# A change to a kernel

A Trainium2 kernel in raw Bass. Each change is traced through the code before it is run; then its result is given, and at the end why.

## The inputs

From the reference program:

~~~python
D_MODEL = 1024
BATCH = 1
SEQ = 512
DEPTH = 2
CHUNK = 64
Q_BLOCK = 128
HEAD_DIM = 64
SB_HEADS = 8
SW_Q_HEADS = 8
SW_KV_HEADS = 2
SW_WINDOW = 128
SW_WINDOW_CHUNKS = SW_WINDOW // CHUNK
SB_W = SB_HEADS * HEAD_DIM
SW_Q_W = SW_Q_HEADS * HEAD_DIM
SW_KV_W = SW_KV_HEADS * HEAD_DIM
AB_IN = 3 * SB_W + SW_Q_W + 2 * SW_KV_W
AB_MIX = SB_W + SW_Q_W
HG_DK = 128
HG_HEADS = D_MODEL // HG_DK
HG_DV = D_MODEL // HG_HEADS
HG_KEY = HG_HEADS * HG_DK
HG_VAL = HG_HEADS * HG_DV
HG_IN = 2 * HG_KEY + 2 * HG_VAL
D_FF = 2816
CONV_W = 3
EPS = 1e-6
N_EVEN = (DEPTH + 1) // 2
N_ODD = DEPTH // 2
kernel_name = "chunk_causal_stickbreak_swa_hgrn2_hybrid"
_drawn_inputs = setup_inputs
def setup_inputs(seed: int = 0) -> dict:
    key = jax.random.key(seed)
    ks = jax.random.split(key, 24)
    f32 = jnp.float32
    def nrm(k, shape, scale):
        return jax.random.normal(k, shape, f32) * scale
    return {
        "x": nrm(ks[0], (BATCH, SEQ, D_MODEL), 1.0),
        "c": nrm(ks[1], (BATCH, D_MODEL), 1.0),
        "ada_w": nrm(ks[2], (DEPTH, D_MODEL, 6 * D_MODEL), 0.5 * D_MODEL ** -0.5),
        "ada_b": nrm(ks[3], (DEPTH, 6 * D_MODEL), 0.01),
        "norm_mix_g": 1.0 + nrm(ks[4], (DEPTH, D_MODEL), 0.02),
        "norm_ffn_g": 1.0 + nrm(ks[5], (DEPTH, D_MODEL), 0.02),
        "ab_w_in": nrm(ks[6], (N_EVEN, D_MODEL, AB_IN), D_MODEL ** -0.5),
        "ab_sinks": nrm(ks[7], (N_EVEN, SW_Q_HEADS), 0.5),
        "ab_w_out": nrm(ks[8], (N_EVEN, AB_MIX, D_MODEL), AB_MIX ** -0.5),
        "hg_w_in": nrm(ks[9], (N_ODD, D_MODEL, HG_IN), D_MODEL ** -0.5),
        "hg_lb_gamma": nrm(ks[10], (DEPTH, HG_KEY), 1.0),
        "hg_onorm_g": 1.0 + nrm(ks[11], (N_ODD, HG_DV), 0.02),
        "hg_w_out": nrm(ks[12], (N_ODD, HG_VAL, D_MODEL), HG_VAL ** -0.5),
        "ffn_w_gate": nrm(ks[13], (DEPTH, D_MODEL, D_FF), D_MODEL ** -0.5),
        "ffn_w_up": nrm(ks[14], (DEPTH, D_MODEL, D_FF), D_MODEL ** -0.5),
        "ffn_conv_w": nrm(ks[15], (DEPTH, CONV_W, D_FF), CONV_W ** -0.5),
        "ffn_conv_b": nrm(ks[16], (DEPTH, D_FF), 0.01),
        "ffn_w_down": nrm(ks[17], (DEPTH, D_FF, D_MODEL), D_FF ** -0.5),
        "final_g": 1.0 + nrm(ks[18], (D_MODEL,), 0.02),
    }
def setup_inputs(seed=0):
    import zlib
    import numpy as np
    out = dict(_drawn_inputs(seed))
    spreads = {}
    factors = {'ada_b': 3.217,
     'norm_mix_g': 6.092,
     'norm_ffn_g': 6.072,
     'ab_sinks': 8.0,
     'hg_onorm_g': 23.357,
     'ffn_conv_b': 8.0,
     'final_g': 8.262}
    for name, (base, spread) in spreads.items():
        noise = np.random.default_rng([zlib.crc32(name.encode()), seed]).standard_normal(out[name].shape)
        drawn = base * np.exp(spread * noise) if base else spread * noise
        out[name] = __import__('jax').numpy.asarray(drawn.astype(out[name].dtype))
    for name, factor in factors.items():
        out[name] = (out[name] * factor).astype(out[name].dtype)
    return out
~~~

## The kernel

This version passes the check below. Parts that the changes do not touch are left out, as marked.

~~~python
from contextlib import ExitStack
import concourse.bass as bass
import numpy as np
from concourse import mybir
F32 = mybir.dt.float32
F32R = mybir.dt.float32r
U32 = mybir.dt.uint32
ALU = mybir.AluOpType
ACT = mybir.ActivationFunctionType
AX = mybir.AxisListType
P = 128
SEQ = 512
D = 1024
DC = D // P
TB = SEQ // P
DEPTH = 2
HEAD = 64
SB_HEADS = 8
SW_HEADS = 8
SW_GROUP = 4
CHUNK = 64
HG_HEADS = 8
D_FF = 2816
FB = D_FF // P
EPS = 1e-6
NEG = -1e30
LOWEST = -3e38
BASE = 8
HALVES = (8, 16, 32, 64)
LEVELS = len(HALVES)
PACKED = 1
SCORE_COPIES = PACKED + 1
E_Q, E_K, E_TAIL, E_LEVEL = 0, 1, 2, 3
BELOW_ONE = 1.0 - 2.0 ** -24
CLAMP = 40.0
EXP_LN_SET = "natural_log_exp_and_others"
GELU_SET = "gelu_apprx_tanh_and_others"
MODS = 6
LAG = 2
KEEP_CLOCK = {1: 4, 2: 4, 3: 2}
LINE = 16
UNIT = 1024
SQ, SK, SV, WQ, WK, WV = 0, 4, 8, 12, 16, 17
QUAD = [SQ, SK, SV, WK]
STEPS0 = [
    ("Q", 0), ("A", 0), ("T", 0), ("u", SQ + 1), ("B", 0), ("u", SK + 1),
    ("A", 1), ("u", WV), ("B", 1), ("C", 1),
    ("A", 2), ("T", 4), ("u", SV + 1), ("B", 2), ("u", SQ + 2),
    ("A", 3), ("T", 1), ("u", SK + 2), ("B", 3), ("u", WQ), ("C", 3),
    ("A", 4), ("u", SV + 2), ("B", 4), ("T", 2), ("u", SQ + 3),
    ("A", 5), ("u", SK + 3), ("B", 5), ("u", WQ + 1), ("C", 5),
    ("A", 6), ("u", SV + 3), ("B", 6), ("T", 3), ("u", WQ + 2),
    ("A", 7), ("u", WQ + 3), ("B", 7), ("L", 0), ("L", 1), ("C", 7),
]
UNITS0 = QUAD + [b for kind, b in STEPS0 if kind == "u"]
HALVES0 = DC // 2
U_IN0 = 0
U_OUT0 = U_IN0 + len(UNITS0)
U_FFN0 = U_OUT0 + DC
U_DOWN0 = U_FFN0 + 2 * FB
U_IN1 = U_DOWN0 + FB
U_OUT1 = U_IN1 + 4 * HG_HEADS
U_FFN1 = U_OUT1 + DC
U_DOWN1 = U_FFN1 + 2 * FB
U_END = U_DOWN1 + FB
HALF = FB // 2
ADA_SLOTS = 3
MOD_IN_UNIT0 = {SQ + 3: 2}
MOD_FROM = 3
GAP_MODS = (4, 9, 10, 11)
QUADRANT = 32
ACC_SLOTS = 2
TURNED, FOLDS = 2, 3
HEAD_BLOCKS = [2, 3, 3, 2, 3, 3, 2, 0]
MISC = (
    ["small", "first0", "first1"]
    + [f"V{b}" if kind == "T" else f"mod{MOD_IN_UNIT0[b]}" for kind, b in STEPS0
       if kind == "T" or kind == "u" and b in MOD_IN_UNIT0]
    + ["mod3", "norm1", "mod5", "mod6", "mod7", "mod8", "norm2"]
    + [name for p in range(HG_HEADS)
       for name in [f"key{p}", f"kv{p}", f"osq{p}"]]
    + ["norm3", "fin"]
)
MISC_AT = {name: i for i, name in enumerate(MISC)}
PAIRS = [U_OUT0, U_FFN0, U_IN1, U_OUT1, U_FFN1]
BEHIND_PAIR = {u + 2: i + 1 for i, u in enumerate(PAIRS)}
HALF_UNIT = UNIT // 2
FREE_OUT0 = (len(UNITS0) - len(QUAD)) // 2
FREE0_FFN = [FREE_OUT0, FREE_OUT0 + FB]
FREE0_IN1 = FREE_OUT0 + FB
Z_OFF = [0, 512, 896, 1152]
Z_LEN = [SEQ - P * j for j in range(TB)]
Z_ALL = sum(Z_LEN)
LATER_FIRST = tuple(reversed(range(TB)))
def constant_tables():
    s = np.arange(P)[:, None]
    q = np.arange(P)[None, :]
    ident = np.eye(P)
    ones = np.ones((P, P))
    suffix = np.where(s >= q, -1.0, 0.0)
    strict = np.where(s < q, 0.0, NEG)
    bands = []
    for first in (-P, 0):
        gap = s // CHUNK - (q + first) // CHUNK
        bands.append(np.where((gap >= 0) & (gap < 2), -np.abs(s - (q + first)), NEG))
    tables = np.concatenate([ident, ones, suffix, -ones, strict] + bands * 2, axis=1)
    placed = (s <= q) & (s // BASE == q // BASE)
    for half in HALVES[PACKED:]:
        placed |= (s // (2 * half) == q // (2 * half)) & (s // half % 2 == 0) & (q // half % 2 == 1)
    levels = np.zeros((P, PACKED, 2 * P))
    n = np.arange(2 * P) % 64
    for j, half in enumerate(HALVES[:PACKED]):
        start = (n // half) * 2 * half
        levels[:, j, :] = (s >= start) & (s < start + half)
    levels = np.concatenate([placed, levels.reshape(P, -1)], axis=1)
    return tables.astype(np.float32), levels.astype(np.float32)
def trunk(nc, x, c, ada_w, ada_b, norm_mix_g, norm_ffn_g, ab_w_in, ab_sinks, ab_w_out, hg_w_in,
          hg_lb_gamma, hg_onorm_g, hg_w_out, ffn_w_gate, ffn_w_up, ffn_conv_w, ffn_conv_b,
          ffn_w_down, final_g, tables, level_masks, out):
    with ExitStack() as ctx:
        def sem(name):
            return ctx.enter_context(nc.semaphore(name))
        def sb(name, shape, dt=F32, scope=ctx):
            return scope.enter_context(nc.sbuf_tensor(name, shape, dt))
        def bank(name):
            return ctx.enter_context(nc.psum_tensor(name, [P, 512], F32))
        xT = sb("xT", [P, DC, SEQ])
        hT_hi = sb("hT_hi", [P, DC, SEQ], F32R)
        with ExitStack() as before:
            x_hat = sb("x_hat", [P, DC, SEQ], F32, before)
# ... lines 131 to 138 left out
        def folded(g):
            at = QUADRANT * (1 + g % 8)
            return ada_sum[:, FOLDS, at:at + QUADRANT]
        normed = sb("normed", [P, 2, SEQ + LINE])
        h32 = sb("h32", [P, 2, SEQ])
        square = sb("square", [P, 2, SEQ])
        sumsq = sb("sumsq", [P, SEQ])
        rstd = sb("rstd", [P, SEQ])
# ... lines 147 to 152 left out
        lower = sb("lower", [P, 3, DC])
        c_now = sb("c_now", [P, LINE])
        sb("stage_pad", [P, 2 * LINE])
        table2 = h32[:].rearrange("p a n -> p (a n)")[:, 0:7 * P]
        small_nat = rstd[:].rearrange("p (a n) -> p a n", a=4)
        with ExitStack() as s0:
# ... lines 159 to 169 left out
            x_unit = [ada_raw[:, 0, :], ada_raw[:, 1, :], ada_raw[:, 2, :], ada_sum[:, 3, :]]
            q_sb = sb("q_sb", [P, 4, SEQ], F32, s0)
            k_sb = sb("k_sb", [P, 4, SEQ], F32, s0)
            q_sw = sb("q_sw", [P, 4, SEQ], F32, s0)
# ... lines 174 to 207 left out
        fin_rstd = rstd
        k_odd = [h32[:, 0, :], h32[:, 1, :], square[:, 0, :], square[:, 1, :]]
        q_odd = [normed[:, 0, LINE:LINE + SEQ], normed[:, 1, LINE:LINE + SEQ], sumsq[:], rstd[:]]
        base_k, base_q = ada_raw[:, 2, 0:SEQ], ada_raw[:, 2, SEQ:2 * SEQ]
# ... lines 212 to 232 left out
        w_bufs = [weights, oT0[:, 5:8, :].rearrange("p a n -> p (a n)")]
        p_bufs = [q_sb[:].rearrange("p a n -> p (a n)"), soft_a, weights]
        pt_bufs = [k_sb[:].rearrange("p a n -> p (a n)"), pt_pair[:, 0, :], pt_pair[:, 1, :]]
        table_in = sem("table_in")
# ... lines 237 to 355 left out
        bias_col = small[:, 0, 0:96]
        c_col = c_now[:, 0:DC]
        mix_g = [small[:, 1, 8 + 8 * i:16 + 8 * i] for i in range(2)]
        ffn_g = [small[:, 1, 24 + 8 * i:32 + 8 * i] for i in range(2)]
# ... lines 360 to 363 left out
        def conv_col(layer, tap, f):
            return small[:, 2 + layer, bass.ds(f + tap * FB, 1)]
# ... lines 366 to 368 left out
        def rows_of(half):
            return slice(HEAD * half, HEAD * half + HEAD)
        def sb_operands(b, half):
            hp = b // 2
            k, q = (k_sb[:, hp, :], q_sb[:, hp, :]) if half == b % 2 else (k_flip[hp], q_flip[hp % 2])
            return k[rows_of(half), :], q[rows_of(half), :]
        def sw_queries(h):
            return q_odd[h // 2] if h % 2 else q_sw[:, h // 2, :]
        def window_block(b, s):
            z = pairs[s][b // 2]
            lo, n = ((0, P), (P, 2 * P), (0, 2 * P), (2 * P, 2 * P))[b]
            at = (0, P, 3 * P, 5 * P)[b]
            return z, lo, at, n
        def level_views(j):
            half = HALVES[j]
            v = cum[:].rearrange("p (b two r) -> p b two r", two=2, r=half)
            e = level_e[:, E_LEVEL + j, :].rearrange("p (b two r) -> p b two r", two=2, r=half)
            mid = v[:, :, 0, half - 1:half].to_broadcast([P, SEQ // (2 * half), half])
            return v[:, :, 0, :], v[:, :, 1, :], mid, e[:, :, 0, :], e[:, :, 1, :]
        def halves(tile, j):
            v = tile.rearrange("p (b two r) -> p b two r", two=2, r=HALVES[j])
            return v[:, :, 0, :], v[:, :, 1, :]
# ... lines 391 to 393 left out
            def slot_free(u):
                sp.wait_ge(lo_done, u - 1 - len(QUAD))
            def load(slot, dst_shape, src):
                a, b = dst_shape
                sp.dma_start(w_raw[:, slot, :].rearrange("p (a b) -> p a b", a=a, b=b),
                             src).then_inc(raw_in[slot], 16)
            def columns(w, at, n=P):
                return w[:, bass.ds(at, n)].rearrange("(k p) n -> p k n", p=P)
            for i in range(TB):
                sp.dma_start(x_nat[:, i, :], x[0, i * P:(i + 1) * P, :]).then_inc(x_in[i], 16)
            def first_ada(h):
                for k in range(DC):
                    src = ada_w[0].rearrange("(p k) (g h n) -> p k g h n", k=DC, g=MODS, h=2)[:, k, 0:2, h, :]
                    sp.dma_start(ada_first[:, DC * (1 - h) + k, :].rearrange("p (g n) -> p g n", g=2), src
                                 ).then_inc(ada_first_in[h][k], 16)
            def quad_load(h):
                for p in range(2):
                    if h:
                        sp.wait_ge(quad_low, p + 1)
                    for i in range(2):
                        rows = ab_w_in[0][h * 512:(h + 1) * 512, :]
                        sp.dma_start(w_raw[:, p, i * 512:(i + 1) * 512].rearrange("p (k n) -> p k n", k=HALVES0),
                                     columns(rows, P * QUAD[2 * p + i])).then_inc(raw_in[p], 16)
            first_ada(0)
            quad_load(0)
            first_ada(1)
            quad_load(1)
            sp.dma_start(table2, tables[:, 2 * P:9 * P]).then_inc(bands_in, 16)
            for u in range(4, len(UNITS0)):
                if u < 6:
                    sp.wait_ge(quad_low, u - 1)
                else:
                    slot_free(u)
                load(u % 2, (DC, P), columns(ab_w_in[0], P * UNITS0[u]))
            def out_units(u0, w):
                with sp.Fori(0, DC // 2) as i:
                    for s in range(2):
                        slot_free(u0 + 2 * i + s)
                        load(s, (DC, P), columns(w, i * (2 * P) + P * s))
            def ffn_units(layer, u0):
                with sp.Fori(0, FB) as f:
                    for s, w in enumerate((ffn_w_gate[layer], ffn_w_up[layer])):
                        slot_free(u0 + 2 * f + s)
                        load(s, (DC, P), columns(w, f * P))
            def down_units(layer, u0):
                w = ffn_w_down[layer]
                def one(n, half, slot, u):
                    slot_free(u)
                    src = w[bass.ds(n * (2 * P), 2 * P), half * 512:half * 512 + 512]
                    load(slot, (2, 512), src.rearrange("(k p) n -> p k n", p=P))
                with sp.Fori(0, HALF // 2) as i:
                    for s in range(2):
                        one(2 * i + s, 0, s, u0 + 2 * i + s)
                one(HALF - 1, 0, 0, u0 + HALF - 1)
                one(0, 1, 1, u0 + HALF)
                with sp.Fori(0, HALF // 2) as i:
                    for s in range(2):
                        one(2 * i + (1 + s), 1, s, u0 + HALF + 1 + 2 * i + s)
            out_units(U_OUT0, ab_w_out[0])
            ffn_units(0, U_FFN0)
            down_units(0, U_DOWN0)
            for h in range(HG_HEADS):
                for n, part in enumerate((1, 0, 2, 3)):
                    slot_free(U_IN1 + 4 * h + n)
                    load(n % 2, (DC, P), columns(hg_w_in[0][:, part * D:(part + 1) * D], h * P))
            out_units(U_OUT1, hg_w_out[0])
            ffn_units(1, U_FFN1)
            down_units(1, U_DOWN1)
            for i in range(TB - 1):
                sp.wait_ge(fin_act, i + 1)
                sp.wait_ge(fin_dve, i + 1)
                sp.dma_start(out[0, i * P:(i + 1) * P, :], out_nat[:, i, :]).then_inc(out_done, 16)
            sp.wait_ge(out_last, 16)
            sp.wait_ge(out_done, 48)
        @block.gpsimd
        def _(pool):
            def load(j):
                g, k = divmod(j, DC)
                layer, which = divmod(g, MODS)
                m = j - 2 * DC
                if m >= ADA_SLOTS:
                    pool.wait_ge(ada_used, m - ADA_SLOTS + 1)
                pool.dma_start(ada_raw[:, m % ADA_SLOTS, :],
                               ada_w[layer].rearrange("(p k) n -> p k n", k=DC)[:, k, which * D:(which + 1) * D]
                               ).then_inc(ada_in[m % ADA_SLOTS], 16)
            pool.memset(small_nat, 0.0).then_inc(small_clear, 1)
            pool.wait_ge(small_clear, 1)
            def rows(dst, lo, n, src):
                pool.dma_start(small_nat[lo:lo + n, dst, :], src).then_inc(small_in, 16)
            rows(0, 0, 96, ada_b.rearrange("l (r p) -> (l r) p", p=P))
            for layer in range(DEPTH):
                rows(2 + layer, 0, 3 * FB, ffn_conv_w[layer].rearrange("w (r p) -> (w r) p", p=P))
                rows(2 + layer, 3 * FB, FB, ffn_conv_b[layer].rearrange("(r p) -> r p", p=P))
            pool.dma_start(sinks[:, 0:SW_HEADS], ab_sinks.partition_broadcast(P).rearrange("p a h -> p (a h)")
                           ).then_inc(const_in, 16)
            pool.wait_ge(unit_mm, len(QUAD))
            for j in range(2 * DC, 11 * DC):
                load(j)
            pool.wait_ge(x_new, 3 * DC)
            pool.dma_start(masks[:], level_masks).then_inc(masks_in, 16)
            pool.wait_ge(ho_full, HG_HEADS)
            for j in range(11 * DC, 12 * DC):
                load(j)
        @block.scalar
        def _(act):
            chain = [0]
            def link(ins):
                chain[0] += 1
                ins.then_inc(act_chain, 1)
                act.wait_ge(act_chain, chain[0])
            def split(u, slot):
                if isinstance(u, int) and u < 4:
                    act.wait_ge(raw_in[slot], 32 * (u // 2 + 1))
                else:
                    act.wait_ge(raw_in[slot], u * 8 + (48 - 8 * slot))
                if isinstance(u, int) and u < 4:
                    dst = (w_hi[:, slot, :], quad_hi[slot])[u // 2]
                else:
                    dst = w_hi[:, slot, :]
                    if isinstance(u, int) and u < 6:
                        act.wait_ge(quad_half, 1)
                    else:
                        act.wait_ge(unit_mm, u - 1)
                nc.scalar.activation(dst, w_raw[:, slot, :], ACT.Copy).then_inc(hi_done, 1)
            def split_first(u):
                act.wait_ge(raw_in[0], u * 8 + 48)
                act.wait_ge(pair_half, BEHIND_PAIR[u])
                nc.scalar.activation(w_hi[:, 0, 0:HALF_UNIT], w_raw[:, 0, 0:HALF_UNIT], ACT.Copy).then_inc(half_hi, 1)
            def split_second(u):
                act.wait_ge(unit_mm, u - 1)
                nc.scalar.activation(w_hi[:, 0, HALF_UNIT:], w_raw[:, 0, HALF_UNIT:], ACT.Copy).then_inc(hi_done, 1)
            def squares(n, dc):
                act.wait_ge(x_new, 8 * n + dc + 1)
                if dc > 2:
                    act.wait_ge(ss_done, 5 * (n - 1) + dc - 2)
                dst = square[:, dc % 2, :] if dc else sumsq[:]
                nc.scalar.activation(dst, xT[:, dc, :], ACT.Square).then_inc(sq_done, 1)
            def root(n):
                act.wait_ge(misc_full, MISC_AT[f"norm{n}"] + 1)
                nc.scalar.activation(rstd[:], misc[:], ACT.Ln, bias=EPS, scale=1.0 / D).then_inc(misc_free, 1)
                act.wait_ge(misc_free, MISC_AT[f"norm{n}"] + 1)
                nc.scalar.activation(rstd[:], rstd[:], ACT.Exp, scale=-0.5).then_inc(rstd_done, 1)
            def modulated(n):
                shift = mod[:, 6 * (n // 2) + 3 * (n % 2), :]
                for dc in range(DC):
                    act.wait_ge(normed_done, 8 * n + dc - 1)
                    nc.scalar.activation(hT_hi[:, dc, :], normed[:, dc % 2, 2:2 + SEQ], ACT.Identity,
                                         bias=shift[:, dc:dc + 1]).then_inc(h_hi, 1)
            def head_hi(src, dc):
                nc.scalar.activation(hT_hi[:, dc, :], src[:, dc, :], ACT.Copy).then_inc(h_hi, 1)
            def rows(dst, lo, n, src):
                act.dma_start(small_nat[lo:lo + n, dst, :], src).then_inc(cols_in, 16)
            def x_squares(i):
                act.wait_ge(x_in[i], 16)
                nc.scalar.activation(x_unit[i], x_nat[:, i, :], ACT.Square, accum_out=sumsq[:, i:i + 1]
                                     ).then_inc(x_square, 1)
            act.dma_start(c_col, c.rearrange("b (p r) -> p (b r)", p=P)).then_inc(c_in, 16)
            act.dma_start(table[:], tables[:, 0:2 * P]).then_inc(table_in, 16)
            act.wait_ge(small_clear, 1)
            rows(1, 48, 16, hg_lb_gamma.rearrange("l (r p) -> (l r) p", p=P))
            rows(1, 8, 16, norm_mix_g.rearrange("l (r p) -> (l r) p", p=P))
            rows(1, 24, 16, norm_ffn_g.rearrange("l (r p) -> (l r) p", p=P))
            rows(1, 40, 8, final_g.rearrange("(r p) -> r p", p=P))
            rows(1, 64, 1, hg_onorm_g)
            act.preload_act_table_set(EXP_LN_SET)
            act.wait_ge(c_in, 16)
            nc.scalar.activation(cond[:, 0, :], c_col, ACT.Exp, scale=-1.0).then_inc(cond_exp, 1)
            for i in range(TB - 1):
                x_squares(i)
            act.wait_ge(misc_full, MISC_AT["small"] + 1)
            nc.scalar.activation(small[:].rearrange("p a n -> p (a n)"), misc[:, 0:4 * 96], ACT.Copy
                                 ).then_inc(misc_free, 1)
            x_squares(TB - 1)
            act.wait_ge(x_square, TB)
            nc.scalar.activation(sumsq[:, 8:8 + TB], sumsq[:, 0:TB], ACT.Ln, bias=EPS, scale=1.0 / D
                                 ).then_inc(x_log, 1)
            act.wait_ge(x_log, 1)
            nc.scalar.activation(sumsq[:, 16:16 + TB], sumsq[:, 8:8 + TB], ACT.Exp, scale=-0.5).then_inc(x_root, 1)
            act.wait_ge(x_root, 1)
            for i in range(TB):
                nc.scalar.activation(x_unit[i], x_nat[:, i, :], ACT.Copy, scale=sumsq[:, 16 + i:17 + i]
                                     ).then_inc(unit_done, 1)
            for dc in range(DC):
                act.wait_ge(unit_full, dc + 1)
                nc.scalar.activation(x_hat[:, dc, :], unit_banks[dc][:], ACT.Copy).then_inc(unit_new, 1)
            split(0, 0)
            split(1, 1)
            def first_norm(h):
                act.wait_ge(first_mods, h + 1)
                for dc in range(HALVES0 * h, HALVES0 * (h + 1)):
                    nc.scalar.activation(hT_hi[:, dc, :], x_hat[:, dc, :], ACT.Identity,
                                         scale=scale_g[:, 0, dc:dc + 1], bias=mod[:, 0, dc:dc + 1]
                                         ).then_inc(h_hi, 1)
                    if dc + 1 < HALVES0 * (h + 1):
                        if dc >= 1:
                            act.wait_ge(h_lo, dc)
                        nc.scalar.activation(normed[:, (dc + 1) % 2, 2:2 + SEQ], x_hat[:, dc + 1, :], ACT.Identity,
                                             scale=scale_g[:, 0, dc + 1:dc + 2], bias=mod[:, 0, dc + 1:dc + 2]
                                             ).then_inc(normed_done, 1)
            def x_rows(dcs):
                for dc in dcs:
                    act.wait_ge(xt_full, dc + 1)
                    nc.scalar.activation(xT[:, dc, :], x_banks[dc][:], ACT.Copy).then_inc(x_new, 1)
# ... lines 597 to 618 left out
            def window_copy(h):
                act.wait_ge(pt_full, 2 * h + 1)
                if h >= 3:
                    act.wait_ge(pv_done, SB_HEADS + (h - 3) // 2 * 2 + 2)
                nc.scalar.activation(pt_bufs[h % 3][:, 0:384], pairs[h % 3][0][:, 0:384], ACT.Copy
                                     ).then_inc(pt_act, 1)
            u = len(QUAD)
            for kind, b in STEPS0:
                if kind == "Q":
                    split(4, 0)
                    split(5, 1)
                    act.wait_ge(unit_mm, 1)
                    nc.scalar.activation(q_sb[:, 0, :], quad_banks[0][:], ACT.Copy, scale=HEAD ** -0.5
                                         ).then_inc(quad_out[0], 1)
                    act.wait_ge(unit_mm, 2)
# ... lines 634 to 636 left out
                elif kind == "u":
                    split(u + 2, u % 2)
                    if b < WQ:
# ... lines 640 to 650 left out
                        else:
                            nc.scalar.activation(q_sb[:, b, :], proj[u % 2][:], ACT.Copy, scale=HEAD ** -0.5
                                                 ).then_inc(proj_free[u % 2], 1)
                    u += 1
# ... lines 655 to 684 left out
            def window_out(h):
                act.wait_ge(pv_done, SB_HEADS + h + 1)
                nc.scalar.activation(oT0[:, 4 + h // 2, :], obank[:], ACT.Copy).then_inc(o_free, 1)
# ... lines 688 to 703 left out
            def out_units(u0, n):
                for o in range(DC):
                    if o == 0:
                        split_first(u0 + 2)
                        split_second(u0 + 2)
                    elif o < DC - 1:
                        split(u0 + o + 2, o % 2)
                    squares(n, o)
                split(u0 + DC + 1, 1)
                root(n)
                modulated(n)
            def ffn(layer, u0, base):
                act.preload_act_table_set(GELU_SET)
                def one(f):
# ... lines 718 to 728 left out
                    act.wait_ge(conv_done, base + f + 1)
                    nc.scalar.activation(square[:, 1, :], square[:, 0, :], ACT.Gelu_apprx_tanh,
                                         bias=conv_col(layer, 3, f)).then_inc(gelu_done, 1)
                    split(u + 3, 1)
# ... lines 733 to 763 left out
            def sigmoid_of_minus(t):
                link(nc.scalar.activation(t, t, ACT.Exp))
                link(nc.scalar.activation(t, t, ACT.Ln, bias=1.0))
                return nc.scalar.activation(t, t, ACT.Exp, scale=-1.0)
            def head_root(o):
                act.wait_ge(misc_full, MISC_AT[f"osq{o}"] + 1)
                if o:
                    act.wait_ge(ho_done, o)
                nc.scalar.activation(square[:, 1, :], misc[:], ACT.Ln, bias=EPS, scale=1.0 / P
                                     ).then_inc(misc_free, 1)
                act.wait_ge(misc_free, MISC_AT[f"osq{o}"] + 1)
                nc.scalar.activation(square[:, 1, :], square[:, 1, :], ACT.Exp, scale=-0.5
                                     ).then_inc(orstd_done, 1)
            def gated_head_hi(o):
                act.wait_ge(ho_done, o + 1)
                nc.scalar.activation(oT_hi[:, o, :], oT1[:, o % 2, :], ACT.Copy).then_inc(h_hi, 1)
            def keys_copy(p):
                act.wait_ge(misc_full, MISC_AT[f"key{p}"] + 1)
                nc.scalar.activation(key_nat[:], misc[:, 0:384].rearrange("p (t n) -> p t n", t=3),
                                     ACT.Copy).then_inc(misc_free, 1)
            def queries_copy(h):
                act.wait_ge(unit_mm, U_IN1 + 4 * h + 2)
                if h:
                    act.wait_ge(lq_done, h)
                nc.scalar.activation(q_hg[:], proj[1][:], ACT.Copy).then_inc(hq_ready, 1)
            f_tile, g_tile = normed[:, 0, 2:2 + SEQ], normed[:, 1, 2:2 + SEQ]
            for h in range(HG_HEADS + 1):
# ... lines 791 to 831 left out
                if h:
                    act.wait_ge(ho_full, p + 1)
                    nc.scalar.activation(square[:, 0, :], obank[:], ACT.Square).then_inc(osq_done, 1)
                if h < HG_HEADS:
                    act.wait_ge(diff_done, 2 * h + 2)
# ... lines 837 to 863 left out
        def _(dve):
            chain = [0]
            def link(ins):
                chain[0] += 1
                ins.then_inc(dve_chain, 1)
                dve.wait_ge(dve_chain, chain[0])
            def split(u, slot):
                dve.wait_ge(hi_done, u + 1)
                nc.vector.tensor_tensor(w_lo[:, slot, :], w_raw[:, slot, :], w_hi[:, slot, :].bitcast(F32),
                                        ALU.subtract).then_inc(lo_done, 1)
            def quad_split(u):
                dve.wait_ge(hi_done, u + 1)
                hi, lo = (w_hi[:, u, :], w_lo[:, u, :]) if u < 2 else (quad_hi[u % 2], quad_lo[u % 2])
                nc.vector.tensor_tensor(lo, w_raw[:, u % 2, :], hi.bitcast(F32), ALU.subtract).then_inc(quad_low, 1)
            def split_first(u):
                dve.wait_ge(half_hi, BEHIND_PAIR[u])
                nc.vector.tensor_tensor(w_lo[:, 0, 0:HALF_UNIT], w_raw[:, 0, 0:HALF_UNIT],
                                        w_hi[:, 0, 0:HALF_UNIT].bitcast(F32), ALU.subtract).then_inc(half_lo, 1)
            def split_second(u):
                dve.wait_ge(hi_done, u + 1)
                nc.vector.tensor_tensor(w_lo[:, 0, HALF_UNIT:], w_raw[:, 0, HALF_UNIT:],
                                        w_hi[:, 0, HALF_UNIT:].bitcast(F32), ALU.subtract).then_inc(lo_done, 1)
            def add_squares(n, dc):
                if 0 < dc < DC - 2:
                    dve.wait_ge(sq_done, 8 * (n - 1) + dc + 1)
                    if 5 * (n - 1) + dc - 1:
                        dve.wait_ge(ss_done, 5 * (n - 1) + dc - 1)
                    nc.vector.tensor_tensor(sumsq[:], sumsq[:], square[:, dc % 2, :], ALU.add).then_inc(ss_done, 1)
            def normalise(n):
                base = h_base[f"norm{n}"]
# ... lines 894 to 909 left out
            def low(base, dc, src):
                dve.wait_ge(h_hi, base + dc + 1)
                nc.vector.tensor_tensor(hT_lo[:, dc, :], src, hT_hi[:, dc, :].bitcast(F32), ALU.subtract
                                        ).then_inc(h_lo, 1)
            def mod_group(g):
                bias = bias_col[:, g * DC:(g + 1) * DC]
                dve.wait_ge(misc_full, MISC_AT[f"mod{g}"] + 1)
                nc.vector.tensor_tensor(mod[:, g, :], misc[:, 0:DC], bias, ALU.add).then_inc(misc_free, 1)
                dve.wait_ge(misc_free, MISC_AT[f"mod{g}"] + 1)
                if g % 3 == 1:
                    nc.vector.scalar_tensor_tensor(out=scale_g[:, g // 3, :], in0=mod[:, g, :], scalar=1.0,
                                                   in1=norm_g[g // 3], op0=ALU.add, op1=ALU.mult
                                                   ).then_inc(mod_ready, 1)
            def gap_mod(g, bank):
                at = GAP_MODS.index(g) + 1
                dve.wait_ge(gap_full, at)
                nc.vector.tensor_tensor(mod[:, g, :], bank[:, 0:DC], bias_col[:, g * DC:(g + 1) * DC], ALU.add
                                        ).then_inc(gap_free, 1)
                dve.wait_ge(gap_free, at)
                if g % 3 == 1:
                    nc.vector.scalar_tensor_tensor(out=scale_g[:, g // 3, :], in0=mod[:, g, :], scalar=1.0,
                                                   in1=norm_g[g // 3], op0=ALU.add, op1=ALU.mult
                                                   ).then_inc(mod_ready, 1)
            dve.wait_ge(table_in, 16)
            nc.vector.tensor_copy(ident_r[:], ident).then_inc(gp_done, 1)
            for h in range(SW_HEADS):
                nc.vector.tensor_scalar(slope_r[:, h, :], ident, 2.0 ** (-8.0 * (h + 1) / SW_HEADS), None,
                                        ALU.mult).then_inc(tables_ready, 1)
            nc.vector.memset(normed[:, 0, 0:2], 0.0).then_inc(small_ready, 1)
            dve.wait_ge(cond_exp, 1)
            link(nc.vector.tensor_scalar(cond[:, 1, :], cond[:, 0, :], 1.0, None, ALU.add))
            link(nc.vector.reciprocal(cond[:, 0, :], cond[:, 1, :]))
            nc.vector.tensor_tensor(cond[:, 2, :], c_col, cond[:, 0, :], ALU.mult).then_inc(cond_ready, 1)
            dve.wait_ge(cond_ready, 1)
            def first_block(h, i):
                k, acc = i, ada_sum[:, h, :]
                dve.wait_ge(ada_first_in[h][k], 16)
                raw, scale = ada_first[:, DC * (1 - h) + k, :], cond[:, 2, k:k + 1]
                if i == 0:
                    nc.vector.tensor_scalar(acc, raw, scale, None, ALU.mult).then_inc(first_used, 1)
                else:
                    dve.wait_ge(first_used, DC * h + i)
                    nc.vector.scalar_tensor_tensor(out=acc, in0=raw, scalar=scale, in1=acc, op0=ALU.mult,
                                                   op1=ALU.add).then_inc(first_used, 1)
            def first_columns(h):
                dcs = slice(HALVES0 * h, HALVES0 * (h + 1))
                dve.wait_ge(misc_full, MISC_AT[f"first{h}"] + 1)
                nc.vector.tensor_tensor(mod[:, 0:2, dcs], misc[:, 0:DC].rearrange("p (g k) -> p g k", g=2),
                                        bias_col[:, 0:2 * DC].rearrange("p (g k) -> p g k", g=2)[:, :, dcs], ALU.add
                                        ).then_inc(misc_free, 1)
                dve.wait_ge(misc_free, MISC_AT[f"first{h}"] + 1)
                nc.vector.scalar_tensor_tensor(out=scale_g[:, 0, dcs], in0=mod[:, 1, dcs], scalar=1.0,
                                               in1=norm_g[0][:, dcs], op0=ALU.add, op1=ALU.mult
                                               ).then_inc(first_mods, 1)
# ... lines 964 to 978 left out
            def ada_block(g, k):
# ... lines 980 to 984 left out
                if k == 0:
                    if g >= 2 + ACC_SLOTS:
                        dve.wait_ge(ada_turned, g - 1 - ACC_SLOTS)
                    nc.vector.tensor_scalar(acc, raw, scale, None, ALU.mult).then_inc(ada_used, 1)
                else:
                    dve.wait_ge(ada_used, m)
# ... lines 991 to 994 left out
            def fold(g, acc, m):
                dve.wait_ge(ada_used, m + 1)
                if g > 2:
                    dve.wait_ge(ada_folded, g - 2)
                nc.vector.transpose(turned, acc).then_inc(ada_turned, 1)
                dve.wait_ge(ada_turned, g - 1)
                nc.vector.tensor_reduce(folded(g), turned.rearrange("p (b r) -> p b r", r=QUADRANT), AX.X, ALU.add
                                        ).then_inc(ada_folded, 1)
            ada_next = [2 * DC]
            def ada_blocks(n):
                for j in range(ada_next[0], ada_next[0] + n):
                    ada_block(*divmod(j, DC))
                ada_next[0] += n
# ... lines 1008 to 1027 left out
            dve.wait_ge(lower_exp, 1)
            link(nc.vector.tensor_scalar(lower[:, 0, :], lower[:, 1, :], 1.0, None, ALU.add))
            link(nc.vector.reciprocal(lower[:, 1, :], lower[:, 0, :]))
            link(nc.vector.tensor_scalar(lower[:, 2, :], lower[:, 1, :], -1.0, 1.0, ALU.mult, ALU.add))
# ... lines 1032 to 1039 left out
            def tile_wait(b):
                n = UNITS0.index(b)
                if n < len(QUAD):
                    dve.wait_ge(quad_out[n], 1)
                else:
                    dve.wait_ge(proj_free[n % 2], (n - len(QUAD)) // 2 + 1)
            def flip(hp):
                for b, src, dst in ((SQ + hp, q_sb[:, hp, :], q_flip[hp % 2]), (SK + hp, k_sb[:, hp, :], k_flip[hp])):
                    tile_wait(b)
                    for half in range(2):
                        nc.vector.tensor_copy(dst[rows_of(1 - half), :], src[rows_of(half), :]).then_inc(flipped, 1)
            nc.vector.memset(tops[:], LOWEST).then_inc(top_done, 1)
            def clear_queries():
                for hp in range(4):
                    nc.vector.memset(q_sw[HEAD:P, hp, :], 0.0).then_inc(q_clear, 1)
                    nc.vector.memset(q_odd[hp][0:HEAD, :], 0.0).then_inc(q_clear, 1)
# ... lines 1056 to 1069 left out
            def window_norm(h):
                s = h % 3
                dve.wait_ge(p_done, h + 1)
                link(nc.vector.tensor_tensor(soft[:, s, 3, :], soft[:, s, 1, :], soft[:, s, 2, :], ALU.add))
                link(nc.vector.reciprocal(soft[:, s, 2, :], soft[:, s, 3, :]))
                for b in range(TB):
                    _, _, at, n = window_block(b, s)
                    nc.vector.tensor_scalar(p_bufs[s][:, at:at + n], p_bufs[s][:, at:at + n],
                                            soft[:, s, 2, b:b + 1], None, ALU.mult).then_inc(p_norm, 1)
            def window_copy(h):
                dve.wait_ge(pt_full, 2 * h + 2)
                if h >= 3:
                    dve.wait_ge(pv_done, SB_HEADS + (h - 3) // 2 * 2 + 2)
                nc.vector.tensor_copy(pt_bufs[h % 3][:, 384:896], pairs[h % 3][1][:]).then_inc(pt_dve, 1)
            u = len(QUAD)
            for kind, b in STEPS0:
# ... lines 1086 to 1095 left out
                elif kind == "u":
                    if b != WQ + 3:
                        split(u + 2, u % 2)
                    if b >= WQ:
# ... lines 1100 to 1104 left out
                        else:
                            hp = b - WQ
                            dve.wait_ge(q_clear, 8)
                            nc.vector.tensor_scalar(q_sw[0:HEAD, hp, :], src[0:HEAD, :], HEAD ** -0.5, None,
                                                    ALU.mult)
                            nc.vector.tensor_scalar(q_odd[hp][HEAD:P, :], src[HEAD:P, :], HEAD ** -0.5, None,
                                                    ALU.mult).then_inc(proj_free[u % 2], 1)
                    if b == WQ + 3:
# ... lines 1113 to 1192 left out
            def ffn(layer, u0, base, first_block, blocks):
                lc = chain[0]
                def one(f, with_block=False):
# ... lines 1196 to 1201 left out
                    dve.wait_ge(proj_free[0], FREE0_FFN[layer] + f + 1)
                    nc.vector.tensor_scalar(square[:, 0, :], normed[:, 0, 0:SEQ], conv_col(layer, 0, f), None,
                                            ALU.mult).then_inc(dve_chain, 1)
                    dve.wait_ge(dve_chain, lc + 2 * f + 1)
                    nc.vector.scalar_tensor_tensor(out=square[:, 0, :], in0=normed[:, 0, 1:1 + SEQ],
                                                   scalar=conv_col(layer, 1, f), in1=square[:, 0, :],
                                                   op0=ALU.mult, op1=ALU.add).then_inc(dve_chain, 1)
                    dve.wait_ge(dve_chain, lc + 2 * f + 2)
                    nc.vector.scalar_tensor_tensor(out=square[:, 0, :], in0=normed[:, 0, 2:2 + SEQ],
                                                   scalar=conv_col(layer, 2, f), in1=square[:, 0, :],
                                                   op0=ALU.mult, op1=ALU.add).then_inc(conv_done, 1)
                    if with_block:
                        ada_blocks(1)
                    dve.wait_ge(unit_mm, u + 2)
                    dve.wait_ge(gelu_done, base + f + 1)
                    nc.vector.tensor_tensor(h32[:, 0, :], proj[1][:], square[:, 1, :], ALU.mult
                                            ).then_inc(gp_done, 1)
                    split(u + 3, 1)
# ... lines 1220 to 1230 left out
            def down(u0, n, gate, last=False):
                def final_scale(dc):
                    dve.wait_ge(x_new, 8 * n + dc + 1)
                    nc.vector.tensor_scalar(fin_x[dc], xT[:, dc, :], fin_g[:, dc:dc + 1], None, ALU.mult
                                            ).then_inc(fin_y, 1)
                def half_out(half, u):
# ... lines 1237 to 1293 left out
            def head_out(o):
                dve.wait_ge(orstd_done, o + 1)
                nc.vector.tensor_tensor(square[:, 1, :], obank[:], square[:, 1, :], ALU.mult
                                        ).then_inc(ho_free, 1)
                dve.wait_ge(ho_free, o + 1)
                nc.vector.scalar_tensor_tensor(out=oT1[:, o % 2, :], in0=square[:, 1, :], scalar=onorm,
                                               in1=gate_o[:, o % 2, :], op0=ALU.mult, op1=ALU.mult
                                               ).then_inc(ho_done, 1)
            def gated_head_lo(o):
                dve.wait_ge(h_hi, h_base["o1"] + o + 1)
                nc.vector.tensor_tensor(oT_lo[:, o, :], oT1[:, o % 2, :], oT_hi[:, o, :].bitcast(F32),
                                        ALU.subtract).then_inc(h_lo, 1)
            f_tile, g_tile = normed[:, 0, 2:2 + SEQ], normed[:, 1, 2:2 + SEQ]
            for h in range(HG_HEADS + 1):
# ... lines 1308 to 1319 left out
                if h < HG_HEADS:
                    dve.wait_ge(unit_mm, u + 1)
                    nc.vector.tensor_scalar(f_tile, proj[0][:], CLAMP, None, ALU.min).then_inc(f_clamped, 1)
                    if h:
                        split(u + 2, 0)
# ... lines 1325 to 1412 left out
            for i in range(TB):
                dve.wait_ge(fin_full, 2 + i)
                nc.vector.tensor_scalar(out_nat[:, i, 512:D], fin_banks[1][i][:], fin_rstd[:, i:i + 1], None,
                                        ALU.mult).then_inc(fin_dve, 1)
        @block.tensor
        def _(pe):
            def mm(dst, weights_ap, moving, start=False, stop=False):
                return nc.tensor.matmul(dst, weights_ap, moving, start=start, stop=stop,
                                        skip_group_check=True)
            def misc_wait(name):
                if MISC_AT[name]:
                    pe.wait_ge(misc_free, MISC_AT[name])
            def parts_ready(u, k=0):
                behind_pair = isinstance(u, int) and u in BEHIND_PAIR
                if behind_pair and k == 0:
                    pe.wait_ge(half_hi, BEHIND_PAIR[u])
                    pe.wait_ge(half_lo, BEHIND_PAIR[u])
                elif k == (DC // 2 if behind_pair else 0):
                    pe.wait_ge(hi_done, u + 1)
                    pe.wait_ge(lo_done, u + 1 - len(QUAD))
            def out_part(u, slot, ks, dst):
                for k in ks:
# ... lines 1435 to 1443 left out
                    elif u in PAIRS and k == DC // 2 - 1:
                        last.then_inc(pair_half, 1)
            def unit(u, slot, dst, h_from=None, mod_group=None):
                for k in range(DC):
                    parts_ready(u, k)
                    if h_from is not None:
                        pe.wait_ge(h_lo, h_from + k + 1)
                    at = slice(k * P, (k + 1) * P)
# ... lines 1452 to 1454 left out
                    if k == DC - 1:
                        last.then_inc(unit_mm, 1)
                    if mod_group is not None:
                        mod_columns(mod_group, k)
            def unit_pair(u, h_from, ks=range(DC), banks=proj):
# ... lines 1460 to 1474 left out
            def norm_sum(n):
                pe.wait_ge(ss_done, 5 * n)
                misc_wait(f"norm{n}")
                mm(misc[:], ones, sumsq[:], start=True)
                for s in range(2):
                    pe.wait_ge(sq_done, 8 * (n - 1) + 7 + s)
                    last = mm(misc[:], ones, square[:, s, :], stop=(s == 1))
                last.then_inc(misc_full, 1)
                if n == 3:
                    gap_columns(11, obank)
                for _ in range(KEEP_CLOCK.get(n, 0)):
                    mm(zb[2][:], ones, sumsq[:], True, True)
            def row_sums(bank, col, src, start, stop):
                for row in range(0, P, QUADRANT):
                    last = mm(bank[row:row + QUADRANT, col:col + 1], src[:, row:row + QUADRANT], ones[:, 0:1],
                              start=start, stop=stop)
                return last
            def columns_of(g, bank, full):
                pe.wait_ge(rows_ready, 1)
                pe.wait_ge(ada_folded, g - 1)
                parts = folded(g).rearrange("p (k a) -> p a k", a=P // QUADRANT)
                for a in range(P // QUADRANT):
                    last = mm(bank[a * QUADRANT:(a + 1) * QUADRANT, 0:DC], same_row, parts[:, a, :], True, True)
                last.then_inc(full, 1)
            def gap_columns(g, bank):
                columns_of(g, bank, gap_full)
            def mod_columns(g, k):
                if k == MOD_FROM:
                    if g not in GAP_MODS:
                        misc_wait(f"mod{g}")
                    columns_of(g, *((obank, gap_full) if g in GAP_MODS else (misc, misc_full)))
            def small_transposes():
                for i in range(4):
                    last = nc.tensor.transpose(misc[:, 96 * i:96 * (i + 1)], small_nat[0:96, i, :], ident[0:96, 0:96])
                last.then_inc(misc_full, 1)
            def x_transpose(i, dc):
                return nc.tensor.transpose(x_banks[dc][:, i * P:(i + 1) * P], x_nat[:, i, dc * P:(dc + 1) * P], ident)
            def first_sums(h):
                for g in range(2):
                    for dc in range(HALVES0):
                        col, at = HALVES0 * g + dc, slice(g * 512 + dc * P, g * 512 + (dc + 1) * P)
                        last = row_sums(misc, col, ada_sum[:, h, at], True, True)
                last.then_inc(misc_full, 1)
# ... lines 1518 to 1520 left out
                def weights_at(parts, i, k):
                    return parts[i // 2][:, 512 * (i % 2) + k * P:512 * (i % 2) + (k + 1) * P]
# ... lines 1523 to 1546 left out
            def x_columns(dcs):
                for dc in dcs:
                    if dc >= 3:
                        pe.wait_ge(x_new, dc - 2)
                    else:
                        pe.wait_ge(unit_new, dc + 2)
                    for i in range(TB):
                        last = x_transpose(i, dc)
                    last.then_inc(xt_full, 1)
# ... lines 1556 to 1560 left out
            def keep_clock(dst, n):
                for _ in range(n):
                    mm(dst[:], ident_r[:], slope_r[:, 0:4, :].rearrange("p a n -> p (a n)"), True, True)
# ... lines 1564 to 1588 left out
            def tile_in(b):
                n = UNITS0.index(b)
                if n < len(QUAD):
                    pe.wait_ge(quad_out[n], 1)
                else:
                    pe.wait_ge(proj_free[n % 2], (n - len(QUAD)) // 2 + 1)
# ... lines 1595 to 1612 left out
            def window_transposes(h):
                pe.wait_ge(p_norm, 4 * h + 4)
                for i in range(7):
                    z, at = (pairs[h % 3][0], i) if i < 3 else (pairs[h % 3][1], i - 3)
                    last = nc.tensor.transpose(z[:, at * P:(at + 1) * P], p_bufs[h % 3][:, i * P:(i + 1) * P],
                                               ident)
                    if i in (2, 6):
                        last.then_inc(pt_full, 1)
# ... lines 1621 to 1724 left out
            def out_units(u0, n):
                for o in range(2, DC):
                    if o >= 4:
                        pe.wait_ge(x_new, 8 * n + o - 3)
                    if n == 3:
                        out_part(u0 + o, o % 2, range(DC), out_banks[o % 4])
                    else:
                        unit(u0 + o, o % 2, first_out_banks[o % 4][:], mod_group={2: 3, DC - 1: 4}.get(o))
                norm_sum(n)
            def ffn(layer, u0, base, h_from):
                pe.wait_ge(proj_free[0], FREE0_FFN[layer])
                pe.wait_ge(gp_done, base + 1)
                unit_pair(u0, h_from)
                def one(f):
                    pe.wait_ge(proj_free[0], FREE0_FFN[layer] + f)
                    unit(u0 + 2 * f, 0, proj[0][:])
                    pe.wait_ge(gp_done, base + f + 1)
                    unit(u0 + 2 * f + 1, 1, proj[1][:])
                one(1)
                with pe.Fori(2, FB) as f:
                    one(f)
            def down(layer, u0, n):
                def one(u, slot, block, first=False, mod_group=None, banks=down_banks[0]):
                    parts_ready(u)
                    for k in range(2):
                        hi = gated_hi[layer][:, bass.ds(block + k, 1), :].rearrange("p a n -> p (a n)")
                        lo = gated_lo[layer][:, bass.ds(block + k, 1), :].rearrange("p a n -> p (a n)")
                        for q in range(4):
# ... lines 1753 to 1758 left out
                            if k == 1 and q == 3:
                                last.then_inc(unit_mm, 1)
                            if mod_group is not None:
                                mod_columns(mod_group, 4 * k + q)
                def last_two(u, slot, block, banks):
# ... lines 1764 to 1781 left out
                def final_sums(src, first=False):
                    if first:
                        misc_wait("fin")
                        pe.wait_ge(misc_free, MISC_AT["fin"] + 1)
                    for i in range(TB):
                        last = row_sums(misc, i, src[:, i * P:(i + 1) * P], first and i == 0, False)
                    return last
                def final_transposes(part, blocks, dcs):
                    for i in blocks:
                        for dc in dcs:
                            at = (dc % 4) * P
                            last = nc.tensor.transpose(fin_banks[part][i][:, at:at + P],
                                                       fin_x[dc][:, i * P:(i + 1) * P], ident)
                    return last
                pe.wait_ge(gp_lo, FB * (layer + 1) - 1)
                one(u0, 0, 0, first=True, mod_group=(5, None)[layer])
                one(u0 + 1, 1, 2, mod_group=(6, None)[layer])
                with pe.Fori(1, HALF // 2 - 1) as i:
                    for s in range(2):
                        one(u0 + 2 * i + s, s, 4 * i + 2 * s)
                one(u0 + HALF - 3, 0, FB - 6, mod_group=(7, None)[layer])
                pe.wait_ge(gp_lo, FB * (layer + 1))
                last_two(u0 + HALF - 2, 1, FB - 4, down_banks[0])
                one(u0 + HALF, 1, 0, first=True, mod_group=(8, None)[layer], banks=down_banks[1])
                with pe.Fori(0, HALF // 2 - 1) as i:
                    for s in range(2):
# ... lines 1808 to 1818 left out
                pe.wait_ge(sq_done, 8 * (n - 1) + 7)
                final_sums(square[:, 0, :])
                pe.wait_ge(fin_y, 6)
                final_transposes(1, range(2), range(4, 6))
                pe.wait_ge(sq_done, 8 * n)
                final_sums(square[:, 1, :]).then_inc(fin_sum, 1)
                pe.wait_ge(fin_y, DC)
                for i in range(2):
# ... lines 1827 to 1882 left out
            def head_square_sum(p):
                pe.wait_ge(osq_done, p + 1)
                misc_wait(f"osq{p}")
                mm(misc[:], ones, square[:, 0, :], True, True).then_inc(misc_full, 1)
            pe.wait_ge(proj_free[0], FREE0_IN1)
            for h in range(HG_HEADS):
# ... lines 1889 to 1925 left out
_INS = ["x", "c", "ada_w", "ada_b", "norm_mix_g", "norm_ffn_g", "ab_w_in", "ab_sinks", "ab_w_out",
        "hg_w_in", "hg_lb_gamma", "hg_onorm_g", "hg_w_out", "ffn_w_gate", "ffn_w_up", "ffn_conv_w",
        "ffn_conv_b", "ffn_w_down", "final_g"]
def kernel(**inputs):
# ... lines 1930 to 1935 left out
    args = [nc.dram_tensor(name, a.shape, mybir.dt.from_np(a.dtype), kind="ExternalInput").ap()
            for name, a in arrays.items()]
    result = nc.dram_tensor("result", (1, SEQ, D), F32, kind="ExternalOutput").ap()
# ... lines 1939 to 1942 left out
~~~

## The check

Each version is built for the chip and then run in the instruction-level simulator with its race detector on. The run must end, and the outputs must be finite and agree with the reference within bounds. A version can fail by a data race, a semaphore race, a deadlock, NaN or inf, wrong values, a read of memory that it has not written, or a refusal by the build. The simulator fills memory that was never written with NaN and refuses most reads of bytes that still belong to an earlier tile.

## Change 1, to the kernel above

~~~diff
--- before.py
+++ after.py
@@ -487,6 +487,9 @@
             pool.dma_start(sinks[:, 0:SW_HEADS], ab_sinks.partition_broadcast(P).rearrange("p a h -> p (a h)")
                            ).then_inc(const_in, 16)
             pool.wait_ge(unit_mm, len(QUAD))
+            tpad = square[:, 0, :]
+            tpad2 = q_sb[:, 3, :]
+            nc.gpsimd.tensor_scalar(tpad, tpad2, c_now[:, 0:1], None, ALU.mult)
             for j in range(2 * DC, 11 * DC):
                 load(j)
             pool.wait_ge(x_new, 3 * DC)
~~~

### Trace

1. The single hunk sits in the `@block.gpsimd` stream, after `pool.wait_ge(unit_mm, len(QUAD))` and before the loads for `j = 16..87`. It names `tpad = square[:, 0, :]` and `tpad2 = q_sb[:, 3, :]`, both [128, 512] F32. It adds `nc.gpsimd.tensor_scalar(tpad, tpad2, c_now[:, 0:1], None, ALU.mult)`. It writes 2 KiB per partition of `square` slot 0, reads slot 3 of `q_sb`, and reads one column of `c_now`. No semaphore is incremented, and no tensor is allocated.

2. Operand legality. All three operands are SBUF tensors. The Trainium skill forbids GPSIMD only PSUM, and none is used here. Input and output are both F32 [128, 512], and the scalar is [128, 1]. Nothing printed gives the build a reason to refuse.

3. Is `c_now[:, 0:1]` ready? It is loaded by `act.dma_start(c_col, ...).then_inc(c_in, 16)`. ACT passes `act.wait_ge(c_in, 16)` before `cond_exp`, and DVE waits on `cond_exp` before building `cond`. The first ada sums need `cond`, `first_mods` follows them, ACT's `first_norm` waits for `first_mods`, and the quad products need that hT_hi. Hence `unit_mm` at 4 carries the load behind it. The scalar read is ordered.

4. Who has written `q_sb[:, 3, :]` by `unit_mm` = 4? The QUAD units are SQ, SK, SV and WK. The printed quad step writes only `q_sb[:, 0, :]`, from `quad_banks[0]`. Slot 3 is written by `nc.scalar.activation(q_sb[:, b, :], proj[u % 2][:], ...)` for b = SQ + 3. In UNITS0 the entries after QUAD run 1, 5, 17, 9, 2, 6, 12, 10, 3, so SQ + 3 has index 12 and its product ends at `unit_mm` = 13. The read comes nine units before the value exists under that name.

5. Does that read meet unwritten bytes? The declarations between `with ExitStack() as s0:` and `q_sb` are left out, as is the place of `ada_first`. `ada_first` holds 16 blocks of 4 KiB, so it plausibly shares the region with these later tensors. Whether the bytes of slot 3 hold start-up data or nothing cannot be settled from the printed lines. An unwritten read remains possible.

6. Is the read ordered with the later ACT write of slot 3? A completion signal that covers the new instruction would be needed, and it has none of its own. Unit SQ + 3 carries mod group 2, whose `columns_of` waits on `ada_folded`, which depends on loads that Pool issues after the new line. Those increments belong to the DMAs. The Trainium skill says a GPSIMD instruction's completion gates only what waits on its semaphore and does not hold back the next Pool instruction. DMA completion therefore does not prove that the Q7 cores finished reading. The pair is unordered: a read against a write.

7. Who else uses `square[:, 0, :]` in this stage? `k_odd = [h32[:, 0, :], h32[:, 1, :], square[:, 0, :], square[:, 1, :]]` makes it `k_odd[2]`, a window or flip key operand during STEPS0. Its exact writers are in left-out lines. The region is live between the quad and the end of layer 0 attention by that naming, and nothing can wait for Pool's write.

8. A printed second user is `squares`: `dst = square[:, dc % 2, :] if dc else sumsq[:]`, written by ACT for dc = 2, 4, 6 after `x_new`. DVE's `add_squares` then reads it for dc = 2 and 4. The waits are `x_new`, `ss_done` and `sq_done`, all raised by other engines' work. None is raised by the new instruction. Even this much later pair has no edge from Pool's write to ACT's write.

9. Could a later Pool instruction supply the edge? Pool afterwards issues `load(j)` with waits on `ada_used`, then the masks DMA after `x_new` at 24. Each increment, `ada_in` or `masks_in`, is attached to a DMA. As in step 6, none is the completion of the tensor_scalar, and the stream contains no drain. The suspicion stands.

10. Other outcomes. No wait was removed and no counter changed, so neither a deadlock nor a semaphore race follows. The value written is dead if it lands early, so wrong values would need an unlucky overlap with `k_odd[2]`.

11. Weighing. The unsignalled write of `square[:, 0, :]`, against the users of `k_odd[2]` and ACT's later squares, is unordered on every schedule. So is the read of `q_sb[:, 3, :]` against ACT's write at SQ + 3. The too-early read would count as unwritten memory only if its bytes have no earlier tenant, which the left-out layout hides. The forecast is a data race, with an unwritten read as the runner-up.

Verdict before the run: it fails with a data race (chance of passing: 3 in 100).

### Result

The version read memory that it had not written, or went out of bounds.

~~~text
RuntimeError: Attempt to read data for sbuf tensor q_sb (id: 36) accessed memory that's potentially conflicting with
  - x_nat (line 124, 
~~~

## Why change 1 failed

Another version passed the same check. Against the failing version:

~~~diff
--- before.py
+++ after.py
@@ -37,7 +37,7 @@
 GELU_SET = "gelu_apprx_tanh_and_others"
 MODS = 6
 LAG = 2
-KEEP_CLOCK = {1: 4, 2: 4, 3: 2}
+KEEP_CLOCK = {}
 LINE = 16
 UNIT = 1024
 SQ, SK, SV, WQ, WK, WV = 0, 4, 8, 12, 16, 17
@@ -487,9 +487,6 @@
             pool.dma_start(sinks[:, 0:SW_HEADS], ab_sinks.partition_broadcast(P).rearrange("p a h -> p (a h)")
                            ).then_inc(const_in, 16)
             pool.wait_ge(unit_mm, len(QUAD))
-            tpad = square[:, 0, :]
-            tpad2 = q_sb[:, 3, :]
-            nc.gpsimd.tensor_scalar(tpad, tpad2, c_now[:, 0:1], None, ALU.mult)
             for j in range(2 * DC, 11 * DC):
                 load(j)
             pool.wait_ge(x_new, 3 * DC)
~~~

The fault is the added operand `tpad2 = q_sb[:, 3, :]`. Pool reads it after `pool.wait_ge(unit_mm, len(QUAD))`, that is at `unit_mm` = 4. In the printed lines slot 3 gets its value only from ACT's copy `nc.scalar.activation(q_sb[:, b, :], proj[u % 2][:], ...)` with b = `SQ + 3`. That unit has index 12 in `UNITS0`, so its product raises `unit_mm` to 13, nine units after the gate.

At the read, the bytes under the name `q_sb` still belong to `x_nat`, the tensor the message names, filled earlier by `sp.dma_start(x_nat[:, i, :], ...)`. The rule that decides is the check's own: most reads of bytes that still belong to an earlier tile are refused.

The passing version deletes the three lines, `tpad`, `tpad2` and the `tensor_scalar`. That removes the read and the write, so it is a cure. It also empties `KEEP_CLOCK`, whose printed use is the repeated `mm(zb[2][:], ones, sumsq[:], True, True)` in `norm_sum`; those products do not touch `q_sb`, so that difference does not bear on the refused read.

A chip has no such ownership test and would take whatever bytes lie there. Their product goes to `square[:, 0, :]` with no increment. No printed line is seen to consume it, but nothing orders the write against later users of `square`. Harm on a chip is therefore unclear, and was not run.

The trace in hindsight. Step 4 found the cause: the read comes "nine units before the value exists under that name". Step 5 then left the matter open because the layout was unprinted, and step 11 went wrong with "The too-early read would count as unwritten memory only if its bytes have no earlier tenant".

That condition was assumed, and the stated check contradicts it. Never-written bytes hold NaN, and most reads of an earlier tenant's bytes are refused, so either layout makes this read a fault of the same kind. The wait at 4 against the first write after 13 was enough, without knowing whether the tenant was `ada_first`, which step 5 guessed, or `x_nat`.

Step 11 also called the `k_odd[2]` pair unordered "on every schedule", though step 7 had said its writers are left out. The missing completion signal in steps 6, 8 and 9 is a fair second suspicion. The run stopped at the read, so no race was shown. The passing version has neither access, so it lacks that fault.

To carry over. When an added instruction reads a slice of a buffer that shares memory with an earlier tensor, compare the semaphore value at its gate with the one at that slice's first write. If the gate comes first and the read runs before that write, this check refuses most such reads, whether or not the bytes had an earlier tenant.
